# A change to a kernel

A Trainium2 kernel in Tile for eight cores. Each change is traced through the code before it is run; then its result is given, and at the end why.

## The inputs

From the reference program:

~~~python
D_MODEL = 1024
BATCH = 1
SEQ = 512
DEPTH = 2
N_MIXERS = 2
N_A = (DEPTH + 1) // 2
N_B = DEPTH // 2
D_RNN = 1280
LRU_BLOCKS = 16
LRU_BLOCK_W = D_RNN // LRU_BLOCKS
LRU_C = 8.0
LRU_CONV_W = 4
ATTN_GROUPS = ((128, 1), (512, 4), (2048, 16))
N_GROUPS = len(ATTN_GROUPS)
N_HEADS = 16
HEAD_DIM = D_MODEL // N_HEADS
D_ATTN = N_HEADS * HEAD_DIM
D_FF = 2816
FF_CONV_W = 3
LN_EPS = 1e-5
DN_ALPHA = (2 * DEPTH) ** 0.25
DN_BETA = (8 * DEPTH) ** -0.25
NEG = -1e30
kernel_name = "hybrid_rglru_dilated_attn_encoder"
_drawn_inputs = setup_float32
def setup_float32(seed: int = 0) -> dict:
    key = jax.random.key(0)
    ks = jax.random.split(key, 20)
    f32 = jnp.float32
    nrm = lambda k, shape, scale: jax.random.normal(k, shape, f32) * scale
    u = jax.random.uniform(ks[9], (N_A, 2, D_RNN), f32, 0.9, 0.999)
    a0 = u ** (1.0 / LRU_C)
    return {
        "x": jax.random.normal(ks[0], (BATCH, SEQ, D_MODEL), f32),
        "ln_g": 1.0 + nrm(ks[1], (DEPTH, 2, D_MODEL), 0.02),
        "ln_b": nrm(ks[2], (DEPTH, 2, D_MODEL), 0.02),
        "rg_w_in": nrm(ks[3], (N_A, D_MODEL, 2 * D_RNN), D_MODEL ** -0.5),
        "rg_conv_w": nrm(ks[4], (N_A, LRU_CONV_W, D_RNN), LRU_CONV_W ** -0.5),
        "rg_conv_b": nrm(ks[5], (N_A, D_RNN), 0.01),
        "rg_w_a": nrm(ks[6], (N_A, 2, LRU_BLOCKS, LRU_BLOCK_W, LRU_BLOCK_W), LRU_BLOCK_W ** -0.5),
        "rg_b_a": nrm(ks[7], (N_A, 2, D_RNN), 0.01),
        "rg_w_x": nrm(ks[8], (N_A, 2, LRU_BLOCKS, LRU_BLOCK_W, LRU_BLOCK_W), LRU_BLOCK_W ** -0.5),
        "rg_b_x": nrm(ks[10], (N_A, 2, D_RNN), 0.01),
        "rg_lam": jnp.log(a0) - jnp.log1p(-a0),
        "rg_w_out": nrm(ks[11], (N_A, D_RNN, D_MODEL), DN_BETA * D_RNN ** -0.5),
        "at_w_qkv": nrm(ks[12], (N_B, D_MODEL, N_GROUPS * 3 * D_ATTN), D_MODEL ** -0.5),
        "at_w_o": nrm(ks[13], (N_B, D_ATTN, D_MODEL), DN_BETA * D_ATTN ** -0.5),
        "ff_w_up": nrm(ks[14], (DEPTH, D_MODEL, 2 * D_FF), D_MODEL ** -0.5),
        "ff_conv_w": nrm(ks[15], (DEPTH, FF_CONV_W, D_FF), FF_CONV_W ** -0.5),
        "ff_conv_b": nrm(ks[16], (DEPTH, D_FF), 0.01),
        "ff_w_down": nrm(ks[17], (DEPTH, D_FF, D_MODEL), DN_BETA * D_FF ** -0.5),
    }
def setup_float32(seed=0):
    import zlib
    import numpy as np
    out = dict(_drawn_inputs(seed))
    spreads = {}
    factors = {'rg_conv_b': 2.672, 'rg_b_a': 64.0, 'rg_b_x': 64.0, 'ff_conv_b': 8.0}
    for name, (base, spread) in spreads.items():
        noise = np.random.default_rng([zlib.crc32(name.encode()), seed]).standard_normal(out[name].shape)
        drawn = base * np.exp(spread * noise) if base else spread * noise
        out[name] = __import__('jax').numpy.asarray(drawn.astype(out[name].dtype))
    for name, factor in factors.items():
        out[name] = (out[name] * factor).astype(out[name].dtype)
    return out
def setup_inputs():
    return {k: jnp.asarray(v).astype(jnp.bfloat16) for k, v in setup_float32(0).items()}
~~~

## The kernel

This version passes the check below. Parts that the changes do not touch are left out, as marked.

~~~python
import numpy as np
from concourse import mybir
import concourse.bass as bass
AF = mybir.ActivationFunctionType
ALU = mybir.AluOpType
AX = mybir.AxisListType
BF = mybir.dt.bfloat16
F32 = mybir.dt.float32
ALPHA = 4.0 ** 0.25
EPS = 1e-5
BIG = 1e30
NH = 2
M = 64 // NH
NQ = 128 // M
CW = 1024 // NQ
HS = 512 // NH
TW = (128, 128, 96)
def input_shard_spec():
    a = ("core_a", "core_b", "hbm")
    return {
        "rg_conv_w": (None, None, a),
        "rg_conv_b": (None, a),
# ... lines 23 to 30 left out
def _tables():
    p = np.arange(128)
    pm = ((p[:, None] % M) == (p[None, :] % M)) / float(NQ)
    c = np.arange(256)
    d0 = np.abs(p[:, None] - (c[None, :] - 64)).astype(np.float64)
    d0 = np.where(d0 <= 64, d0, BIG)
    a = np.abs(p[:, None] - p[None, :])
    d1 = np.where(a <= 64, 4.0 * a, BIG)
    d2 = np.where(a % 4 == 0, 4.0 * a, BIG)
    e1 = (p[:, None] % 32) == np.arange(32)[None, :]
    e2 = (p[:, None] // 4) == np.arange(32)[None, :]
    el = (p[:, None] // 32) == np.arange(4)[None, :]
    er = (p[:, None] % 4) == np.arange(4)[None, :]
    b16 = np.concatenate([d0, d1, d2, e1, e2, el, er], axis=1)
    sl = np.exp2(-8.0 * np.arange(1, 17, dtype=np.float32) / 16).astype(np.float32)
# ... lines 46 to 50 left out
def kernel(tc, ins, outs):
    nc = tc.nc
    V, A, P, T, SY = nc.vector, nc.scalar, nc.gpsimd, nc.tensor, nc.sync
# ... lines 54 to 57 left out
    sc_d = nc.inline_tensor(sc_np, name="tsc")
    cst = tc.sbuf_pool(name="cst", bufs=1)
    big = tc.sbuf_pool(name="big", bufs=5)
    work = tc.sbuf_pool(name="work", bufs=2)
    psm = tc.psum_pool(name="psm", bufs=5)
    psz = tc.psum_pool(name="psz", bufs=2)
    pst = tc.psum_pool(name="pst", bufs=1)
    with cst as cp, big as bp, work as wp, psm as pm, psz as pz, pst as pt:
        rgp_cm = tc.sbuf_pool(name="rgp", bufs=1)
        rp = rgp_cm.__enter__()
        xrp_cm = tc.sbuf_pool(name="xrp", bufs=1)
        xp = xrp_cm.__enter__()
        pid = SY.partition_id()
        xr = xp.tile([128, 4, 1024], BF, name="xr")
        xsrc = ins["x"][0].rearrange("(t p) d -> p t d", p=128)
        wrm = cp.tile([128, 256], BF, name="wrm")
        V.memset(wrm[:], 0.0)
        identt = cp.tile([128, 128], BF, name="ident")
        P.memset(identt[:], 0.0)
        P.affine_select(out=identt[:], in_=identt[:], compare_op=ALU.not_equal, fill=1.0, base=0,
                        pattern=[[-1, 128]], channel_multiplier=1)
        ident = identt[:]
        tin = pt.tile([128, 512], F32, name="tin")
        def gate(inst, on):
            tc.add_manual_dep(inst.ins, on.ins.name,
                              mybir.DependencyInfo(mybir.DependencyClass.Sync, mybir.DependencyReason.DATA), reason="pacing")
        def order(inst, on):
            tc.add_manual_dep(inst.ins, on.ins.name,
                              mybir.DependencyInfo(mybir.DependencyClass.NoSync, mybir.DependencyReason.DATA), reason="order")
        def warm(n, src=None):
            for _ in range(n):
                w = wrm if src is None else src
                k = w.shape[0]
                T.matmul(tin[:, 256:512], lhsT=wrm[0:k, 0:128], rhs=w[:, 0:256], start=False, stop=True, skip_group_check=True)
        for t in (0, 2):
            A.dma_start(out=xr[:, t:t + 2, :], in_=xsrc[:, t:t + 2, :])
        win = rp.tile([128, 8, 2, 160], BF, name="win")
        wsrc = ins["rg_w_in"][0].rearrange("(k p) (g c) -> p k g c", p=128, g=2)
        for g in (1, 0):
            SY.dma_start(out=win[:, :, g, :], in_=wsrc[:, :, g, bass.ds(pid * 160, 160)])
        V.memset(tin[:], 0.0)
        warm(14)
        wA = rp.tile([128, 2, 2, 160], BF, name="wA")
        wB = rp.tile([32, 2, 2, 160], BF, name="wB")
        P.memset(wA[:], 0.0)
        P.memset(wB[:, :, :, 0:80], 0.0)
        for gi, nm in enumerate(("rg_w_a", "rg_w_x")):
            src = ins[nm][0].rearrange("d n c e -> n c d e")
            SY.dma_start(out=wA[0:80, gi, :, 0:80], in_=src[0])
            SY.dma_start(out=wA[80:128, gi, :, 80:160], in_=src[1, 0:48])
            SY.dma_start(out=wB[:, gi, :, 80:160], in_=src[1, 48:80])
        prg = cp.tile([11, 192], BF, name="prg")
        A.dma_start(out=prg[0:4, 0:160], in_=ins["rg_conv_w"][0])
        A.dma_start(out=prg[4:5, 0:160], in_=ins["rg_conv_b"][:, :])
        A.dma_start(out=prg[5:7, 0:160], in_=ins["rg_b_a"][0])
        A.dma_start(out=prg[7:9, 0:160], in_=ins["rg_b_x"][0])
        A.dma_start(out=prg[9:11, 0:160], in_=ins["rg_lam"][0])
        pff = cp.tile([8, 352], BF, name="pff")
        A.dma_start(out=pff[0:6, :], in_=ins["ff_conv_w"].rearrange("l k c -> (l k) c"))
        A.dma_start(out=pff[6:8, :], in_=ins["ff_conv_b"][:, :])
        pmt = cp.tile([128, 128], F32, name="pmt")
        A.dma_start(out=pmt[:], in_=pm_d[:])
        scs = cp.tile([128, 2], F32, name="scs")
        SY.dma_start(out=scs[:], in_=sc_d[bass.ds(pid, 1)].rearrange("r p c -> (r p) c"))
        wout = []
        for b in range(2):
            w = bp.tile([128, 8, 1024], BF, name=f"wout{b}", tag="w16")
            wsr = ins["rg_w_out"][0].rearrange("(r c) n -> c r n", c=160)
            SY.dma_start(out=w[0:(128, 32)[b]], in_=wsr[(0, 128)[b]:(128, 160)[b]])
            wout.append(w)
        grow = cp.tile([128, 4, CW], BF, name="grow")
        brow = cp.tile([128, 4, CW], BF, name="brow")
        for q in range(NQ):
            for dst, nm in ((grow, "ln_g"), (brow, "ln_b")):
                src = ins[nm].rearrange("i j c -> (i j) c")[:, q * CW:(q + 1) * CW]
                SY.dma_start(out=dst[q * M:(q + 1) * M, :, :], in_=src.unsqueeze(0).broadcast_to([M, 4, CW]))
        xot = cp.tile([128, NH, CW], BF, name="xot")
# ... lines 135 to 138 left out
        wup = []
        wdn = []
        usr = [ins["ff_w_up"][l].rearrange("(k p) (g c) -> p k g c", p=128, g=2) for l in range(2)]
        dsr = [ins["ff_w_down"][l].rearrange("(r c) n -> c r n", c=352) for l in range(2)]
        def load(out, src, on):
            dm = SY.dma_start(out=out, in_=src)
            if on is not None:
                gate(dm, on)
        def load_up(l, on=None):
            w = cp.tile([128, 8, 2, 352], BF, name=f"wup{l}", tag="wup")
            for g in (1, 0):
                load(w[:, :, g, :], usr[l][:, :, g, bass.ds(pid * 352, 352)], on)
            wup.append(w)
        def load_dn(l, t, hf, on=None):
            if hf == 0:
                wdn[l].append(bp.tile([128, 8, 1024], BF, name=f"wdn{l}{t}", tag="w16"))
            w = wdn[l][t]
            load(w[0:TW[t], hf * 4:hf * 4 + 4, :], dsr[l][t * 128:t * 128 + TW[t], hf * 4:hf * 4 + 4, :], on)
        load_up(0)
        wdn += [[], []]
        load_dn(0, 0, 0)
        load_dn(0, 0, 1)
        load_dn(0, 1, 0)
        tb = cp.tile([128, NB16], BF, name="tb")
        e1, e2 = tb[:, 512:544], tb[:, 544:576]
        el, er = tb[:, 576:580], tb[:, 580:584]
        epsr = cp.tile([128, 2], F32, name="epsr")
        P.memset(epsr[:, 0:1], 0.0)
        P.memset(epsr[:, 1:2], EPS)
        def ctile(shape, name, dt=BF):
            return cp.tile(shape, dt, name=name)
        xT = [[ctile([128, 8, HS], f"xT{s}_{h}") for h in range(NH)] for s in range(2)]
        xT.append(xT[0])
        yR = [ctile([128, 8, 2, M], f"yR{h}") for h in range(NH)]
        hR = [[ctile([128, 8, 3, M], f"hR{l}_{h}") for h in range(NH)] for l in range(2)]
# ... lines 174 to 176 left out
        hS0 = [ctile([128, 8, 3, M], f"hS_{h}") for h in range(NH)]
        hS = [hS0, hS0]
        oS = [ctile([128, 8, M], f"oS{h}") for h in range(NH)]
        xS = [[ctile([128, 8, M], f"xS{s}_{h}") for h in range(NH)] for s in range(3)]
        fS = [ctile([128, CW], f"fS{h}") for h in range(NH)]
        for l in range(1):
            for h in range(NH):
                P.memset(hS[l][h][96:128, :, 2, :], 0.0)
                for p0 in (32, 64, 96):
                    P.memset(yS[h][p0:p0 + 32, :, 1, :], 0.0)
        shared = [t[:] for g in (xT[0], xT[1], yR, hR[0], hR[1], oR) for t in g]
        def tr_ps():
            return pm.tile([128, 1024], BF, name="trp", tag="mm")
        xT0 = rp.tile([128, 8, 512], BF, name="xT0")
        for t in range(4):
            pp = tr_ps()
            for k in range(8):
                T.transpose(pp[:, k * 128:(k + 1) * 128], xr[:, t, k * 128:(k + 1) * 128], ident)
            pv = pp[:].rearrange("p (k n) -> p k n", k=8)
            V.tensor_copy(xT0[:, 0:5, t * 128:(t + 1) * 128], pv[:, 0:5, :])
            A.copy(xT0[:, 5:8, t * 128:(t + 1) * 128], pv[:, 5:8, :])
        xrp_cm.__exit__(None, None, None)
        prt = cp.tile([128, 2, 16], F32, name="prt")
        V.tensor_copy(prg[:, 160:192], prg[:, 128:160])
        pp = tr_ps()
        T.transpose(pp[:, 0:11], prg[:, 0:128], ident[0:11, 0:11])
        T.transpose(pp[0:64, 16:27], prg[:, 128:192], ident[0:11, 0:11])
        V.tensor_copy(prt[:, 0, 0:11], pp[:, 0:11])
        V.tensor_copy(prt[0:64, 1, 0:11], pp[0:64, 16:27])
        fft = cp.tile([128, 3, 8], F32, name="fft")
        pp = tr_ps()
        for t in range(3):
            T.transpose(pp[0:TW[t], t * 8:t * 8 + 8], pff[:, t * 128:t * 128 + TW[t]], ident[0:8, 0:8])
        V.tensor_copy(fft[:, 0:2, :], pp[:, 0:16].rearrange("p (b c) -> p b c", b=2))
        V.tensor_copy(fft[0:96, 2, :], pp[0:96, 16:24])
        pu3 = cp.tile([128, 3, 3], F32, name="pu3")
        V.memset(pu3[:, 2, :], 0.0)
        V.tensor_copy(pu3[:, 0, :], prt[:, 0, 5:11:2])
        V.tensor_copy(pu3[:, 1, :], prt[:, 0, 6:11:2])
        V.tensor_copy(pu3[0:32, 2, :], prt[0:32, 1, 5:11:2])
        V.tensor_copy(pu3[32:64, 2, :], prt[32:64, 1, 6:11:2])
        hb = cp.tile([128, 3, 2], F32, name="hb")
        kk = cp.tile([128, 3], F32, name="kk")
        nkk = cp.tile([128, 3], F32, name="nkk")
        V.tensor_scalar(out=nkk[:], in0=pu3[:, :, 2], scalar1=-1.0, scalar2=0.0, op0=ALU.mult, op1=ALU.add)
        A.activation(out=kk[:], in_=nkk[:], func=AF.Softplus)
        V.tensor_scalar(out=nkk[:], in0=kk[:], scalar1=4.0, scalar2=0.0, op0=ALU.mult, op1=ALU.add)
        V.tensor_scalar(out=kk[:], in0=kk[:], scalar1=-4.0, scalar2=0.0, op0=ALU.mult, op1=ALU.add)
        V.tensor_scalar(out=hb[:], in0=pu3[:, :, 0:2], scalar1=0.5, scalar2=0.0, op0=ALU.mult, op1=ALU.add)
        dgA = rp.tile([128, 4, 128], BF, name="dgA")
        dgB = rp.tile([32, 4, 32], BF, name="dgB")
        for k in range(4):
            V.tensor_scalar(out=dgA[:, k, :], in0=ident, scalar1=prt[:, 0, k:k + 1], scalar2=0.0, op0=ALU.mult, op1=ALU.add)
            V.tensor_scalar(out=dgB[:, k, :], in0=ident[0:32, 0:32], scalar1=prt[0:32, 1, k:k + 1], scalar2=0.0,
                            op0=ALU.mult, op1=ALU.add)
        mhalf = cp.tile([128, 1], F32, name="mhalf")
        P.memset(mhalf[:], -0.5)
        res = []
        for h in range(NH):
            r0 = cp.tile([128, CW], BF, name=f"res0_{h}")
            P.tensor_scalar(out=r0[:], in0=xo[h], scalar1=ALPHA, scalar2=0.0, op0=ALU.mult, op1=ALU.add)
            res.append(r0)
        def mmtile():
            return pm.tile([128, 512], F32, name="mmt", tag="mm")
        with tc.collective(replica_groups=[list(range(8))], shared_outs=shared, sems=8 * NH) as cc, \
                tc.manual_schedule(engines={mybir.EngineType.PE, mybir.EngineType.SP}):
            sems = list(cc.sems)
            def a2a(dst, src, pat):
                s = sems.pop()
                inc = cc.remote_dma_broadcast_einops(dst[:], src[:], remote_sem=s, rearrange=pat)
                cc.wait_inc(s, inc, acquire=[dst[:]])
            def allg(dst, src, pat):
                s = sems.pop()
                inc = cc.remote_dma_broadcast_einops(dst, src, remote_sem=s, repeat=pat)
                cc.wait_inc(s, inc, acquire=[dst])
            rtp_cm = tc.sbuf_pool(name="rtp", bufs=1, reuse_waits="tile")
            rtp = rtp_cm.__enter__()
            def inproj(ps, g, c0, n):
                for k in range(8):
                    T.matmul(ps, lhsT=win[:, k, g, c0:c0 + n], rhs=xT0[:, k, :], start=(k == 0), stop=(k == 7))
            urs = []
            for c0, n in ((0, 128), (128, 32)):
                pu = mmtile()
                inproj(pu[0:n, :], 1, c0, n)
                ur = rtp.tile([n, 516], BF, name=f"ur{c0}")
                P.memset(ur[:, 0:2], 0.0)
                P.memset(ur[:, 514:516], 0.0)
                V.tensor_copy(ur[:, 2:514], pu[0:n, :])
                urs.append(ur)
            pc = mmtile()
            for k in range(4):
                T.matmul(pc[:], lhsT=dgA[:, k, :], rhs=urs[0][:, k:k + 512], start=(k == 0), stop=(k == 3))
            uA = rtp.tile([128, 512], BF, name="uA")
            V.tensor_scalar(out=uA[:], in0=pc[:], scalar1=prt[:, 0, 4:5], scalar2=0.0, op0=ALU.add, op1=ALU.add)
            pc = mmtile()
            for k in range(4):
                T.matmul(pc[0:32, :], lhsT=dgB[:, k, :], rhs=urs[1][:, k:k + 512], start=(k == 0), stop=(k == 3))
            for k in range(4):
                T.matmul(pc[32:64, :], lhsT=dgB[:, k, :], rhs=urs[1][:, k:k + 512][:, ::-1], start=(k == 0), stop=(k == 3),
                         tile_position=(0, 32))
            uB = rtp.tile([64, 512], BF, name="uB")
            V.tensor_scalar(out=uB[:], in0=pc[0:64, :], scalar1=prt[0:64, 1, 4:5], scalar2=0.0, op0=ALU.add, op1=ALU.add)
            us = (uA, uA, uB)
            NP = (128, 128, 64)
            gp = {}
            for key in ((0, 0), (0, 1), (1, 0), (1, 1)):
                gp[key] = mmtile()
                T.matmul(gp[key][:], lhsT=wA[:, key[1], key[0], 0:128], rhs=uA[:], start=True, stop=False)
            for key in ((0, 0), (0, 1), (1, 0), (1, 1)):
                T.matmul(gp[key][:], lhsT=wB[:, key[1], key[0], 0:128], rhs=uB[0:32, :], start=False, stop=True)
            def gates(u, gi):
                if u < 2:
                    return gp[u, gi]
                ps = mmtile()
                T.matmul(ps[0:32, :], lhsT=wA[:, gi, 0, 128:160], rhs=uA[:], start=True, stop=False)
                T.matmul(ps[0:32, :], lhsT=wB[:, gi, 0, 128:160], rhs=uB[0:32, :], start=False, stop=True)
                T.matmul(ps[32:64, :], lhsT=wB[:, gi, 1, 128:160], rhs=uB[0:32, ::-1], start=True, stop=False, tile_position=(0, 32))
                T.matmul(ps[32:64, :], lhsT=wA[:, gi, 1, 128:160], rhs=uA[:, ::-1], start=False, stop=True, tile_position=(0, 32))
                return ps
            aas, qs, ius = [], [], []
            for u in range(3):
                n = NP[u]
                pa, px = gates(u, 0), gates(u, 1)
                t1 = rtp.tile([128, 512], F32, name=f"ta{u}", tag="ta", bufs=2)
                A.activation(out=t1[0:n], in_=pa[0:n, :], func=AF.Tanh, scale=0.5, bias=hb[0:n, u, 0:1])
                t2 = rtp.tile([128, 512], BF, name=f"ti{u}", tag="ti", bufs=2)
                A.activation(out=t2[0:n], in_=px[0:n, :], func=AF.Tanh, scale=0.5, bias=hb[0:n, u, 1:2])
                a_ = rtp.tile([n, 512], F32, name=f"aa{u}")
                A.activation(out=a_[:], in_=t1[0:n], func=AF.Exp, scale=kk[0:n, u:u + 1], bias=kk[0:n, u:u + 1])
                th_ = rtp.tile([128, 512], BF, name=f"th{u}", tag="th", bufs=2)
                A.activation(out=th_[0:n], in_=t1[0:n], func=AF.Tanh, scale=nkk[0:n, u:u + 1], bias=nkk[0:n, u:u + 1])
                a2_ = rtp.tile([128, 512], BF, name=f"a2{u}", tag="a2", bufs=2)
                P.tensor_tensor(out=a2_[0:n], in0=a_[:], in1=a_[:], op=ALU.mult)
                q_ = rtp.tile([n, 512], BF, name=f"q{u}")
                V.scalar_tensor_tensor(out=q_[:], in0=a2_[0:n], scalar=1.0, in1=th_[0:n], op0=ALU.add, op1=ALU.mult)
                iu = rtp.tile([n, 512], BF, name=f"iu{u}")
                V.scalar_tensor_tensor(out=iu[:], in0=t2[0:n], scalar=1.0, in1=us[u][0:n], op0=ALU.add, op1=ALU.mult)
                aas.append(a_)
                qs.append(q_)
                ius.append(iu)
            gps = []
            for b, (c0, n) in enumerate(((0, 128), (128, 32))):
                pg = pz.tile([128, 512], F32, name="z", tag="z")
# ... lines 320 to 324 left out
            for b, n in enumerate((128, 32)):
                g = rtp.tile([n, 512], BF, name=f"gl{b}")
# ... lines 327 to 329 left out
            for u in range(3):
                V.tensor_tensor(out=ius[u][:], in0=ius[u][:], in1=qs[u][:], op=ALU.mult)
                t = rtp.tile([NP[u], 512], BF, name=f"hs{u}")
# ... lines 333 to 337 left out
            hB = rtp.tile([32, 512], BF, name="hB")
# ... lines 339 to 351 left out
            def proj(z, lts, rhs_fn, rs, firsts):
                T.matmul(z[:, 0:CW], lhsT=ident, rhs=rs[:], start=True, stop=False, skip_group_check=True)
                n = len(lts)
                for j, lt in enumerate(lts):
                    for q in range(NQ):
                        m = T.matmul(z[q * M:(q + 1) * M, 0:CW], lhsT=lt, rhs=rhs_fn(j, q), start=False, stop=(j == n - 1),
                                     tile_position=(0, q * M), skip_group_check=True)
                        if not firsts:
                            firsts.append(m)
                    yield
            def lnorm(h, z, s):
                bs = wp.tile([128, 6], F32, name="bs")
                st = wp.tile([128, 2], F32, name="st")
# ... lines 365 to 370 left out
                ms = wp.tile([128, 2], F32, name="ms")
                V.tensor_tensor(out=ms[:], in0=pstat[:, 0:2], in1=epsr[:], op=ALU.add)
                var = wp.tile([128, 1], F32, name="var")
                V.scalar_tensor_tensor(out=var[:], in0=ms[:, 0:1], scalar=ms[:, 0:1], in1=ms[:, 1:2], op0=ALU.mult, op1=ALU.subtract)
                V.tensor_scalar(out=var[:], in0=var[:], scalar1=-1.0, scalar2=EPS, op0=ALU.mult, op1=ALU.max)
                rstd = wp.tile([128, 1], F32, name="rstd")
                P.tensor_tensor(out=rstd[:], in0=var[:], in1=mhalf[:], op=ALU.pow)
                zg = wp.tile([128, CW], F32, name="zg")
                V.scalar_tensor_tensor(out=zg[:], in0=z[:, 0:CW], scalar=ms[:, 0:1], in1=grow[:, s, :], op0=ALU.subtract, op1=ALU.mult)
                xn = fS[h] if s == 3 else wp.tile([128, CW], BF, name="xn")
# ... lines 381 to 393 left out
                V.tensor_copy(xS[s][h][:].rearrange("p (q t) i -> p t q i", t=nt),
                              pp[:, 0:nt * 128].rearrange("p (t q i) -> p t q i", t=nt, q=NQ))
                allg(xT[s][h][:].rearrange("p k (r n) -> p k r n", r=8), xS[s][h][:], "R p k n -> S p k R n")
                rn = cp.tile([128, CW], BF, name=f"res{s + 1}_{h}", tag=f"res_{h}", bufs=2)
                P.tensor_scalar(out=rn[:], in0=xn[:], scalar1=ALPHA, scalar2=0.0, op0=ALU.mult, op1=ALU.add)
                res[h] = rn
                yield
            def run(g, n=1000):
                for _ in range(n):
                    if next(g, g) is g:
                        return
            def mix(lts, rhs_fn, s, b1, b2, hook=None):
                zs = [pz.tile([128, 512], F32, name=f"z{s}{h}", tag="z") for h in range(NH)]
                f0, f1 = [], []
                run(proj(zs[0], lts[0], rhs_fn, res[0], f0))
                if hook:
                    hook("dnA", f0[0])
                l0 = lnorm(0, zs[0], s)
                next(l0)
                p1 = proj(zs[1], lts[1], rhs_fn, res[1], f1)
                run(p1, b1)
                next(l0)
                run(p1, b2)
                run(l0)
                run(p1)
                if hook:
                    hook("dnB", f1[0])
                l1 = lnorm(1, zs[1], s)
                next(l1)
                warm(3)
                next(l1)
                warm(9)
                run(l1)
                if s < 3:
                    warm(2)
            def hook_rg(at, on):
                if at == "dnA":
                    load_dn(0, 1, 1, on)
                    load_dn(0, 2, 0, on)
            mix([[yR[h][0:(128, 32)[b], r, b, :] for b in range(2) for r in range(8)] for h in range(NH)],
                lambda j, q: wout[j // 8][0:(128, 32)[j // 8], j % 8, q * CW:(q + 1) * CW], 0, 3, 5, hook_rg)
            def ffn(l, s, hook):
                xin = xT[s]
                gsb = [cp.tile([128, 516], BF, name=f"gsb{l}_{t}", tag=f"gsb{t}") for t in range(3)]
                for t in range(3):
                    P.memset(gsb[t][:, 0:2], 0.0)
                    P.memset(gsb[t][:, 514:516], 0.0)
                def up(h):
                    pss = []
                    for t in range(3):
                        w = TW[t]
                        ps = mmtile()
                        for g in (1, 0):
                            for k in range(8):
                                m = T.matmul(ps[0:w, g * 256:(g + 1) * 256], lhsT=wup[l][:, k, g, t * 128:t * 128 + w],
                                             rhs=xin[h][:, k, :], start=(k == 0), stop=(k == 7))
                                if t == 0 and g == 1 and k == 0:
                                    hook("up" + "AB"[h], m)
                        A.copy(gsb[t][0:w, 2 + h * HS:2 + (h + 1) * HS], ps[0:w, 256:512])
                        pss.append(ps)
                    return pss
                def act(h, pss):
                    for t in range(3):
                        w, ps, gs = TW[t], pss[t], gsb[t]
                        c0 = 2 + h * HS
                        acc = wp.tile([128, HS], F32, name="acc")
                        A.activation(out=acc[0:w], in_=ps[0:w, 256:512], func=AF.Identity,
                                     scale=fft[0:w, t, l * 3 + 1:l * 3 + 2], bias=fft[0:w, t, 6 + l:7 + l])
                        V.scalar_tensor_tensor(out=acc[0:w], in0=gs[0:w, c0 - 1:c0 - 1 + HS], scalar=fft[0:w, t, l * 3:l * 3 + 1],
                                               in1=acc[0:w], op0=ALU.mult, op1=ALU.add)
                        V.scalar_tensor_tensor(out=acc[0:w], in0=gs[0:w, c0 + 1:c0 + 1 + HS], scalar=fft[0:w, t, l * 3 + 2:l * 3 + 3],
                                               in1=acc[0:w], op0=ALU.mult, op1=ALU.add)
                        ge = wp.tile([128, HS], BF, name="ge")
                        A.activation(out=ge[0:w], in_=acc[0:w], func=AF.Gelu_apprx_tanh)
                        V.tensor_tensor(out=hS[l][h][0:w, :, t, :], in0=ps[0:w, 0:256].rearrange("p (s i) -> p s i", s=8),
                                        in1=ge[0:w].rearrange("p (s i) -> p s i", s=8), op=ALU.mult)
                    a2a(hR[l][h], hS[l][h], "R p S t n -> S p R t n")
                psA = up(0)
                for t in range(3):
                    w = TW[t]
                    ph = tin[:, 8 + t:9 + t]
                    for k in range(8):
                        T.matmul(ph[0:w, 0:1], lhsT=wup[l][:, k, 1, t * 128:t * 128 + w],
                                 rhs=xin[1][:, k, 0:1], start=(k == 0), stop=(k == 7))
                    V.tensor_copy(gsb[t][0:w, 2 + HS:3 + HS], ph[0:w, 0:1])
                act(0, psA)
                psB = up(1)
                act(1, psB)
                warm(6)
                mix([[hR[l][h][0:TW[t], r, t, :] for r in range(8) for t in range(3)] for h in range(NH)],
                    lambda j, q: wdn[l][j % 3][0:TW[j % 3], j // 3, q * CW:(q + 1) * CW], 2 * l + 1, 0, 12, hook)
            atp_cm = tc.sbuf_pool(name="atp", bufs=1, reuse_waits="tile")
            ap_ = atp_cm.__enter__()
            wqkv = ap_.tile([128, 8, 9, 128], BF, name="wqkv")
            qsrc = ins["at_w_qkv"][0].rearrange("(k p) (j c) -> p k j c", p=128, j=9)
            def load_qkv(js, on):
                for j in js:
                    load(wqkv[:, :, j, :], qsrc[:, :, j, bass.ds(pid * 128, 128)], on)
            wo = bp.tile([128, 8, 1024], BF, name="wo", tag="w16")
            osrc = ins["at_w_o"][0].rearrange("(r p) n -> p r n", p=128)
            def hook0(at, on):
                if at == "upA":
                    load_dn(0, 2, 1, on)
                    load_qkv((0, 1), on)
                elif at == "upB":
                    load_qkv((3, 4, 6), on)
                elif at == "dnA":
                    load_qkv((7, 2), on)
                else:
                    load(tb[:], b16_d[:], on)
                    load_qkv((5,), on)
            def hook1(at, on):
                if at == "upA":
                    load_dn(1, 2, 1, on)
# ... lines 508 to 510 left out
            def qk_mm(g, which, h):
                if h == 0:
                    qk[g, which] = mmtile()
                for k in range(8):
                    m = T.matmul(qk[g, which][:, h * HS:(h + 1) * HS], lhsT=wqkv[:, k, g * 3 + which, :], rhs=x2[h][:, k, :],
                                 start=(k == 0), stop=(k == 7))
                return m
            def qk_ev(g, which):
                ps = qk[g, which]
                t = ap_.tile([128, 512], BF, name=f"qk{g}{which}")
                if g == 0:
                    o_ap, i_ap = t[:], ps[:]
                else:
                    o_ap = t[:].rearrange("p (r a) -> p a r", r=4)
                    i_ap = ps[:].rearrange("p (a r) -> p a r", r=4)
                qk[g, which] = t
                return V.tensor_copy(o_ap, i_ap) if which else A.copy(o_ap, i_ap)
# ... lines 528 to 532 left out
            x2c = ap_.tile([128, 8, 512], BF, name="x2c")
# ... lines 534 to 556 left out
            va = ap_.tile([128, 12, 4, 64], BF, name="va")
            P.memset(va[:, :, 1:3, :], 1.0)
            bias = cp.tile([128, 2, 512], F32, name="bias")
            for hd in range(2):
                P.tensor_scalar(out=bias[:, hd, :], in0=tb[:, 0:512], scalar1=scs[:, hd:hd + 1], scalar2=0.0, op0=ALU.mult, op1=ALU.add)
            s32 = bp.tile([128, 2, 8, 256], F32, name="s32", tag="w16")
            pr = ap_.tile([128, 2, 8, 256], BF, name="pr")
            mx = ap_.tile([128, 2, 8], F32, name="mx")
            nmx = ap_.tile([128, 2, 8], F32, name="nmx")
            def band(t):
                return (64 if t == 0 else 0), (192 if t == 3 else 256)
            def values_band():
                ps = pz.tile([128, 512], F32, name="vb", tag="z")
                for m in range(3):
                    for k in range(8):
                        T.matmul(ps[:, m * 128:(m + 1) * 128], lhsT=x2c[:, k, m * 128 + 64:m * 128 + 192], rhs=wqkv[:, k, 2, :],
                                 start=(k == 0), stop=(k == 7))
                for p0, c0 in ((0, 448), (64, 0)):
                    for k in range(8):
                        T.matmul(ps[p0:p0 + 64, 384:512], lhsT=x2c[:, k, c0:c0 + 64], rhs=wqkv[:, k, 2, :], start=(k == 0), stop=(k == 7),
                                 tile_position=(0, p0))
                A.copy(va[:, 0:4, 0::3, :], ps[:].rearrange("p (m c d) -> p m c d", m=4, c=2))
            def values_dil(r):
                ps = pz.tile([128, 512], F32, name=f"v{r}", tag="z")
                for k in range(8):
                    T.matmul(ps[:, 0:256], lhsT=x2c[:, k, r::4], rhs=wqkv[:, k, 5::3, :], start=(k == 0), stop=(k == 7))
                A.copy(va[:].rearrange("p (g r) c d -> p g r c d", g=3)[:, 1:3, r, 0::3, :],
                       ps[:, 0:256].rearrange("p (g c d) -> p g c d", g=2, c=2))
# ... lines 585 to 603 left out
            def joint_max(hd):
                mb = ap_.tile([128, 8], BF, name="mb", bufs=2)
                V.tensor_scalar(out=mb[:], in0=mx[:, hd, :], scalar1=-1.0, scalar2=0.0, op0=ALU.mult, op1=ALU.add)
                ra = ap_.tile([128, 32, 4], BF, name="ra", bufs=2)
                V.tensor_tensor(out=ra[:], in0=e1.unsqueeze(2).broadcast_to([128, 32, 4]),
                                in1=mb[:, 4:8].unsqueeze(1).broadcast_to([128, 32, 4]), op=ALU.mult)
                rb = ap_.tile([128, 4, 32], BF, name="rb", bufs=2)
# ... lines 611 to 619 left out
            def prob_t(hd):
                out = []
                for u in range(2):
                    pp = tr_ps()
                    for i in range(8):
                        t, sd = 4 * u + i // 2, i % 2
                        if t == 0 and sd == 0:
                            T.transpose(pp[64:128, 0:128], pr[:, hd, 0, 64:128], ident, tile_position=(0, 64))
                        elif t == 3 and sd == 1:
                            T.transpose(pp[0:64, i * 128:(i + 1) * 128], pr[:, hd, 3, 128:192], ident)
                        else:
                            T.transpose(pp[:, i * 128:(i + 1) * 128], pr[:, hd, t, sd * 128:(sd + 1) * 128], ident)
                    pT = ap_.tile([128, 1024], BF, name=f"pT{hd}{u}", tag=f"pT{u}")
                    if u == 0:
                        P.memset(pT[0:64, 0:128], 0.0)
                        P.memset(pT[64:128, 896:1024], 0.0)
                        V.tensor_copy(pT[:, 128:896], pp[:, 128:896])
                        A.copy(pT[64:128, 0:128], pp[64:128, 0:128])
                        A.copy(pT[0:64, 896:1024], pp[0:64, 896:1024])
                    else:
                        V.tensor_copy(pT[:], pp[:])
                    out.append(pT)
                return out
            def attend(hd, pTs):
                ops = pz.tile([128, 512], F32, name=f"o{hd}", tag="z")
                def vh(i):
                    return va[:, i, 2 * hd:2 * hd + 2, :].rearrange("p c d -> p (c d)")
# ... lines 647 to 653 left out
                for r in range(4):
                    for g in range(2):
                        T.matmul(ops[:, r:512:4], lhsT=vh(4 + 4 * g + r), rhs=pTs[1][:, (2 * r + g) * 128:(2 * r + g + 1) * 128],
                                 start=False, stop=(g == 1), skip_group_check=True)
                vs, ds_ = (slice(0, 64), slice(64, 128)) if hd == 0 else (slice(64, 128), slice(0, 64))
                ld = ap_.tile([128, 512], F32, name="ld")
                order(A.activation(out=ld[vs, :], in_=ops[ds_, :], func=AF.Ln), pl)
                rc = ap_.tile([128, 512], F32, name="rc")
                A.activation(out=rc[vs, :], in_=ld[vs, :], func=AF.Exp, scale=-1.0)
                for h in range(NH):
                    V.tensor_tensor(out=oS[h][vs], in0=ops[vs, h * HS:(h + 1) * HS].rearrange("p (s i) -> p s i", s=8),
                                    in1=rc[vs, h * HS:(h + 1) * HS].rearrange("p (s i) -> p s i", s=8), op=ALU.mult)
            scores(0)
            values_band()
# ... lines 668 to 676 left out
            pT1 = prob_t(1)
            attend(1, pT1)
            for h in range(NH):
                a2a(oR[h], oS[h], "R p S n -> S p R n")
            warm(14)
            mix([[oR[h][:, r, :] for r in range(8)] for h in range(NH)],
                lambda j, q: wo[:, j, q * CW:(q + 1) * CW], 2, 6, 2)
            atp_cm.__exit__(None, None, None)
            ffn(1, 2, hook1)
~~~

## The check

Each version is built for the chip and then run in the instruction-level simulator with its race detector on. The run must end, and the outputs must be finite and agree with the reference within bounds. A version can fail by a data race, a semaphore race, a deadlock, NaN or inf, wrong values, a read of memory that it has not written, or a refusal by the build. The simulator fills memory that was never written with NaN and refuses most reads of bytes that still belong to an earlier tile. Tile gives a tile its slot at its first write; tiles of one tag take their slots in the order in which the code first writes them, while other ready work may be reordered; a deadlock over slots is found when the kernel is built.

## Change 1, to the kernel above

~~~diff
--- before.py
+++ after.py
@@ -67,7 +67,6 @@
         rp = rgp_cm.__enter__()
         xrp_cm = tc.sbuf_pool(name="xrp", bufs=1)
         xp = xrp_cm.__enter__()
-        pid = SY.partition_id()
         xr = xp.tile([128, 4, 1024], BF, name="xr")
         xsrc = ins["x"][0].rearrange("(t p) d -> p t d", p=128)
         wrm = cp.tile([128, 256], BF, name="wrm")
@@ -90,7 +89,8 @@
                 k = w.shape[0]
                 T.matmul(tin[:, 256:512], lhsT=wrm[0:k, 0:128], rhs=w[:, 0:256], start=False, stop=True, skip_group_check=True)
         for t in (0, 2):
-            A.dma_start(out=xr[:, t:t + 2, :], in_=xsrc[:, t:t + 2, :])
+            SY.dma_start(out=xr[:, t:t + 2, :], in_=xsrc[:, t:t + 2, :])
+        pid = SY.partition_id()
         win = rp.tile([128, 8, 2, 160], BF, name="win")
         wsrc = ins["rg_w_in"][0].rearrange("(k p) (g c) -> p k g c", p=128, g=2)
         for g in (1, 0):
@@ -188,6 +188,8 @@
         def tr_ps():
             return pm.tile([128, 1024], BF, name="trp", tag="mm")
         xT0 = rp.tile([128, 8, 512], BF, name="xT0")
+        ms1 = tc.manual_schedule(engines={mybir.EngineType.PE, mybir.EngineType.DVE})
+        ms1.__enter__()
         for t in range(4):
             pp = tr_ps()
             for k in range(8):
@@ -195,40 +197,8 @@
             pv = pp[:].rearrange("p (k n) -> p k n", k=8)
             V.tensor_copy(xT0[:, 0:5, t * 128:(t + 1) * 128], pv[:, 0:5, :])
             A.copy(xT0[:, 5:8, t * 128:(t + 1) * 128], pv[:, 5:8, :])
+        ms1.__exit__(None, None, None)
         xrp_cm.__exit__(None, None, None)
-        prt = cp.tile([128, 2, 16], F32, name="prt")
-        V.tensor_copy(prg[:, 160:192], prg[:, 128:160])
-        pp = tr_ps()
-        T.transpose(pp[:, 0:11], prg[:, 0:128], ident[0:11, 0:11])
-        T.transpose(pp[0:64, 16:27], prg[:, 128:192], ident[0:11, 0:11])
-        V.tensor_copy(prt[:, 0, 0:11], pp[:, 0:11])
-        V.tensor_copy(prt[0:64, 1, 0:11], pp[0:64, 16:27])
-        fft = cp.tile([128, 3, 8], F32, name="fft")
-        pp = tr_ps()
-        for t in range(3):
-            T.transpose(pp[0:TW[t], t * 8:t * 8 + 8], pff[:, t * 128:t * 128 + TW[t]], ident[0:8, 0:8])
-        V.tensor_copy(fft[:, 0:2, :], pp[:, 0:16].rearrange("p (b c) -> p b c", b=2))
-        V.tensor_copy(fft[0:96, 2, :], pp[0:96, 16:24])
-        pu3 = cp.tile([128, 3, 3], F32, name="pu3")
-        V.memset(pu3[:, 2, :], 0.0)
-        V.tensor_copy(pu3[:, 0, :], prt[:, 0, 5:11:2])
-        V.tensor_copy(pu3[:, 1, :], prt[:, 0, 6:11:2])
-        V.tensor_copy(pu3[0:32, 2, :], prt[0:32, 1, 5:11:2])
-        V.tensor_copy(pu3[32:64, 2, :], prt[32:64, 1, 6:11:2])
-        hb = cp.tile([128, 3, 2], F32, name="hb")
-        kk = cp.tile([128, 3], F32, name="kk")
-        nkk = cp.tile([128, 3], F32, name="nkk")
-        V.tensor_scalar(out=nkk[:], in0=pu3[:, :, 2], scalar1=-1.0, scalar2=0.0, op0=ALU.mult, op1=ALU.add)
-        A.activation(out=kk[:], in_=nkk[:], func=AF.Softplus)
-        V.tensor_scalar(out=nkk[:], in0=kk[:], scalar1=4.0, scalar2=0.0, op0=ALU.mult, op1=ALU.add)
-        V.tensor_scalar(out=kk[:], in0=kk[:], scalar1=-4.0, scalar2=0.0, op0=ALU.mult, op1=ALU.add)
-        V.tensor_scalar(out=hb[:], in0=pu3[:, :, 0:2], scalar1=0.5, scalar2=0.0, op0=ALU.mult, op1=ALU.add)
-        dgA = rp.tile([128, 4, 128], BF, name="dgA")
-        dgB = rp.tile([32, 4, 32], BF, name="dgB")
-        for k in range(4):
-            V.tensor_scalar(out=dgA[:, k, :], in0=ident, scalar1=prt[:, 0, k:k + 1], scalar2=0.0, op0=ALU.mult, op1=ALU.add)
-            V.tensor_scalar(out=dgB[:, k, :], in0=ident[0:32, 0:32], scalar1=prt[0:32, 1, k:k + 1], scalar2=0.0,
-                            op0=ALU.mult, op1=ALU.add)
         mhalf = cp.tile([128, 1], F32, name="mhalf")
         P.memset(mhalf[:], -0.5)
         res = []
@@ -254,15 +224,52 @@
             def inproj(ps, g, c0, n):
                 for k in range(8):
                     T.matmul(ps, lhsT=win[:, k, g, c0:c0 + n], rhs=xT0[:, k, :], start=(k == 0), stop=(k == 7))
-            urs = []
+            ms2 = tc.manual_schedule(engines={mybir.EngineType.DVE})
+            ms2.__enter__()
+            urs, pus = [], []
             for c0, n in ((0, 128), (128, 32)):
-                pu = mmtile()
-                inproj(pu[0:n, :], 1, c0, n)
+                pus.append(mmtile())
                 ur = rtp.tile([n, 516], BF, name=f"ur{c0}")
                 P.memset(ur[:, 0:2], 0.0)
                 P.memset(ur[:, 514:516], 0.0)
-                V.tensor_copy(ur[:, 2:514], pu[0:n, :])
                 urs.append(ur)
+            inproj(pus[0][:], 1, 0, 128)
+            prt = cp.tile([128, 2, 16], F32, name="prt")
+            V.tensor_copy(prg[:, 160:192], prg[:, 128:160])
+            pp = tr_ps()
+            T.transpose(pp[:, 0:11], prg[:, 0:128], ident[0:11, 0:11])
+            T.transpose(pp[0:64, 16:27], prg[:, 128:192], ident[0:11, 0:11])
+            V.tensor_copy(prt[:, 0, 0:11], pp[:, 0:11])
+            V.tensor_copy(prt[0:64, 1, 0:11], pp[0:64, 16:27])
+            fft = cp.tile([128, 3, 8], F32, name="fft")
+            pp = tr_ps()
+            for t in range(3):
+                T.transpose(pp[0:TW[t], t * 8:t * 8 + 8], pff[:, t * 128:t * 128 + TW[t]], ident[0:8, 0:8])
+            V.tensor_copy(fft[:, 0:2, :], pp[:, 0:16].rearrange("p (b c) -> p b c", b=2))
+            V.tensor_copy(fft[0:96, 2, :], pp[0:96, 16:24])
+            pu3 = cp.tile([128, 3, 3], F32, name="pu3")
+            V.memset(pu3[:, 2, :], 0.0)
+            V.tensor_copy(pu3[:, 0, :], prt[:, 0, 5:11:2])
+            V.tensor_copy(pu3[:, 1, :], prt[:, 0, 6:11:2])
+            V.tensor_copy(pu3[0:32, 2, :], prt[0:32, 1, 5:11:2])
+            V.tensor_copy(pu3[32:64, 2, :], prt[32:64, 1, 6:11:2])
+            hb = cp.tile([128, 3, 2], F32, name="hb")
+            kk = cp.tile([128, 3], F32, name="kk")
+            nkk = cp.tile([128, 3], F32, name="nkk")
+            V.tensor_scalar(out=nkk[:], in0=pu3[:, :, 2], scalar1=-1.0, scalar2=0.0, op0=ALU.mult, op1=ALU.add)
+            A.activation(out=kk[:], in_=nkk[:], func=AF.Softplus)
+            V.tensor_scalar(out=nkk[:], in0=kk[:], scalar1=4.0, scalar2=0.0, op0=ALU.mult, op1=ALU.add)
+            V.tensor_scalar(out=kk[:], in0=kk[:], scalar1=-4.0, scalar2=0.0, op0=ALU.mult, op1=ALU.add)
+            V.tensor_scalar(out=hb[:], in0=pu3[:, :, 0:2], scalar1=0.5, scalar2=0.0, op0=ALU.mult, op1=ALU.add)
+            dgA = rp.tile([128, 4, 128], BF, name="dgA")
+            dgB = rp.tile([32, 4, 32], BF, name="dgB")
+            for k in range(4):
+                V.tensor_scalar(out=dgA[:, k, :], in0=ident, scalar1=prt[:, 0, k:k + 1], scalar2=0.0, op0=ALU.mult, op1=ALU.add)
+                V.tensor_scalar(out=dgB[:, k, :], in0=ident[0:32, 0:32], scalar1=prt[0:32, 1, k:k + 1], scalar2=0.0,
+                                op0=ALU.mult, op1=ALU.add)
+            V.tensor_copy(urs[0][:, 2:514], pus[0][:])
+            inproj(pus[1][0:32, :], 1, 128, 32)
+            V.tensor_copy(urs[1][:, 2:514], pus[1][0:32, :])
             pc = mmtile()
             for k in range(4):
                 T.matmul(pc[:], lhsT=dgA[:, k, :], rhs=urs[0][:, k:k + 512], start=(k == 0), stop=(k == 3))
@@ -276,6 +283,7 @@
                          tile_position=(0, 32))
             uB = rtp.tile([64, 512], BF, name="uB")
             V.tensor_scalar(out=uB[:], in0=pc[0:64, :], scalar1=prt[0:64, 1, 4:5], scalar2=0.0, op0=ALU.add, op1=ALU.add)
+            ms2.__exit__(None, None, None)
             us = (uA, uA, uB)
             NP = (128, 128, 64)
             gp = {}
@@ -431,7 +439,7 @@
                     load_dn(0, 1, 1, on)
                     load_dn(0, 2, 0, on)
             mix([[yR[h][0:(128, 32)[b], r, b, :] for b in range(2) for r in range(8)] for h in range(NH)],
-                lambda j, q: wout[j // 8][0:(128, 32)[j // 8], j % 8, q * CW:(q + 1) * CW], 0, 3, 5, hook_rg)
+                lambda j, q: wout[j // 8][0:(128, 32)[j // 8], j % 8, q * CW:(q + 1) * CW], 0, 5, 11, hook_rg)
             def ffn(l, s, hook):
                 xin = xT[s]
                 gsb = [cp.tile([128, 516], BF, name=f"gsb{l}_{t}", tag=f"gsb{t}") for t in range(3)]
@@ -452,36 +460,49 @@
                         A.copy(gsb[t][0:w, 2 + h * HS:2 + (h + 1) * HS], ps[0:w, 256:512])
                         pss.append(ps)
                     return pss
-                def act(h, pss):
+                def act(h, pss, halo=None):
+                    n = HS if halo is None else HS - 1
+                    c0 = 2 + h * HS
+                    acc = wp.tile([128, 3, HS], F32, name="acc", bufs=1)
+                    ge = wp.tile([128, 3, HS], BF, name="ge", bufs=1)
+                    def right(t, a, b):
+                        w = TW[t]
+                        V.scalar_tensor_tensor(out=acc[0:w, t, a:b], in0=gsb[t][0:w, c0 + 1 + a:c0 + 1 + b], scalar=fft[0:w, t, l * 3 + 2:l * 3 + 3],
+                                               in1=acc[0:w, t, a:b], op0=ALU.mult, op1=ALU.add)
                     for t in range(3):
-                        w, ps, gs = TW[t], pss[t], gsb[t]
-                        c0 = 2 + h * HS
-                        acc = wp.tile([128, HS], F32, name="acc")
-                        A.activation(out=acc[0:w], in_=ps[0:w, 256:512], func=AF.Identity,
+                        w, gs = TW[t], gsb[t]
+                        A.activation(out=acc[0:w, t, :], in_=pss[t][0:w, 256:512], func=AF.Identity,
                                      scale=fft[0:w, t, l * 3 + 1:l * 3 + 2], bias=fft[0:w, t, 6 + l:7 + l])
-                        V.scalar_tensor_tensor(out=acc[0:w], in0=gs[0:w, c0 - 1:c0 - 1 + HS], scalar=fft[0:w, t, l * 3:l * 3 + 1],
-                                               in1=acc[0:w], op0=ALU.mult, op1=ALU.add)
-                        V.scalar_tensor_tensor(out=acc[0:w], in0=gs[0:w, c0 + 1:c0 + 1 + HS], scalar=fft[0:w, t, l * 3 + 2:l * 3 + 3],
-                                               in1=acc[0:w], op0=ALU.mult, op1=ALU.add)
-                        ge = wp.tile([128, HS], BF, name="ge")
-                        A.activation(out=ge[0:w], in_=acc[0:w], func=AF.Gelu_apprx_tanh)
-                        V.tensor_tensor(out=hS[l][h][0:w, :, t, :], in0=ps[0:w, 0:256].rearrange("p (s i) -> p s i", s=8),
-                                        in1=ge[0:w].rearrange("p (s i) -> p s i", s=8), op=ALU.mult)
+                        V.scalar_tensor_tensor(out=acc[0:w, t, :], in0=gs[0:w, c0 - 1:c0 - 1 + HS], scalar=fft[0:w, t, l * 3:l * 3 + 1],
+                                               in1=acc[0:w, t, :], op0=ALU.mult, op1=ALU.add)
+                        right(t, 0, n)
+                        A.activation(out=ge[0:w, t, 0:n], in_=acc[0:w, t, 0:n], func=AF.Gelu_apprx_tanh)
+                    if halo:
+                        halo()
+                        for t in range(3):
+                            right(t, n, HS)
+                        A.activation(out=ge[:, 0:2, n:HS], in_=acc[:, 0:2, n:HS], func=AF.Gelu_apprx_tanh)
+                        A.activation(out=ge[0:96, 2, n:HS], in_=acc[0:96, 2, n:HS], func=AF.Gelu_apprx_tanh)
+                    for t in range(3):
+                        w = TW[t]
+                        V.tensor_tensor(out=hS[l][h][0:w, :, t, :], in0=pss[t][0:w, 0:256].rearrange("p (s i) -> p s i", s=8),
+                                        in1=ge[0:w, t, :].rearrange("p (s i) -> p s i", s=8), op=ALU.mult)
                     a2a(hR[l][h], hS[l][h], "R p S t n -> S p R t n")
+                def halo():
+                    for t in range(3):
+                        w = TW[t]
+                        ph = tin[:, 8 + t:9 + t]
+                        for k in range(8):
+                            T.matmul(ph[0:w, 0:1], lhsT=wup[l][:, k, 1, t * 128:t * 128 + w],
+                                     rhs=xin[1][:, k, 0:1], start=(k == 0), stop=(k == 7))
+                        V.tensor_copy(gsb[t][0:w, 2 + HS:3 + HS], ph[0:w, 0:1])
                 psA = up(0)
-                for t in range(3):
-                    w = TW[t]
-                    ph = tin[:, 8 + t:9 + t]
-                    for k in range(8):
-                        T.matmul(ph[0:w, 0:1], lhsT=wup[l][:, k, 1, t * 128:t * 128 + w],
-                                 rhs=xin[1][:, k, 0:1], start=(k == 0), stop=(k == 7))
-                    V.tensor_copy(gsb[t][0:w, 2 + HS:3 + HS], ph[0:w, 0:1])
-                act(0, psA)
+                act(0, psA, halo)
                 psB = up(1)
                 act(1, psB)
                 warm(6)
                 mix([[hR[l][h][0:TW[t], r, t, :] for r in range(8) for t in range(3)] for h in range(NH)],
-                    lambda j, q: wdn[l][j % 3][0:TW[j % 3], j // 3, q * CW:(q + 1) * CW], 2 * l + 1, 0, 12, hook)
+                    lambda j, q: wdn[l][j % 3][0:TW[j % 3], j // 3, q * CW:(q + 1) * CW], 2 * l + 1, 0, 4, hook)
             atp_cm = tc.sbuf_pool(name="atp", bufs=1, reuse_waits="tile")
             ap_ = atp_cm.__enter__()
             wqkv = ap_.tile([128, 8, 9, 128], BF, name="wqkv")
@@ -680,6 +701,6 @@
                 a2a(oR[h], oS[h], "R p S n -> S p R n")
             warm(14)
             mix([[oR[h][:, r, :] for r in range(8)] for h in range(NH)],
-                lambda j, q: wo[:, j, q * CW:(q + 1) * CW], 2, 6, 2)
+                lambda j, q: wo[:, j, q * CW:(q + 1) * CW], 2, 8, 0)
             atp_cm.__exit__(None, None, None)
             ffn(1, 2, hook1)
~~~

### Trace

1. Hunks in order.
 - `pid` moves below the two `xr` loads, which go from the A queue to SY.
 - `ms1`, a manual schedule of PE and DVE, wraps the four input transposes (`pm`, tag "mm", 5 slots).
 - The parameter block (`prt`, `fft`, `pu3`, `hb`, `kk`, `nkk`, `dgA`, `dgB`) moves into the collective, between `inproj(pus[0]...)` and the `urs[0]` copy, under `ms2` (DVE). `ms2` closes after `uB`.
 - `mix` splits become (5, 11), (0, 4) and (8, 0).
 - `act` gets `acc` [128,3,256] F32 and `ge` [128,3,256] BF, both bufs=1. The last column of half 0 is delayed until `halo()`, which takes over the old halo code.

2. `pid`. Its first reader is the `win` load, `bass.ds(pid * 160, 160)`, below the new position. Later readers (`scs`, `load_up`, `load_qkv`) come after that. The `xr` loads use no `pid`, and a plain load is legal from SY. `xr` is still written whole: t=0 gives 0:2, t=2 gives 2:4.

3. `ms1`. Trip t=0: eight transposes into one `pp`, then the V copy takes k 0:5 and the A copy takes 5:8. Trip t=3 takes the fourth slot. PE never waits on a later DVE item, because each copy depends only on the transposes before it. `wrm` and `tin` are set by V earlier, outside the block. No cycle.

4. Moved block: does any reader now precede its writer? `dgA` is first read by the conv matmul after `inproj(pus[1])`; `dgB` by the next group; `prt[:, 0, 4:5]` by `uA`. Outside the block, `hb`, `kk` and `nkk` are first read in the gates loop after `ms2`, and `fft` in `ffn`. Between the old and new places stand `mhalf`, the `r0` tiles (Pool reading `xo` and `ALPHA`), the helpers, the openings of the collective, of `rtp` and of `ms2`, the loop that makes `pus` and the `ur` tiles with their Pool memsets, and `inproj(pus[0]...)`. None reads a moved name. All names keep their spelling.

5. PSUM slots in that stretch. `pus.append(mmtile())` runs twice before the `pp` tiles, but slots go at first write: `pus[0]`, `pp`, `pp`, `pus[1]`, `pc`, `pc`. After the four input tiles, `pus[0]` takes the fifth slot and the two `pp` take the slots of input tiles 0 and 1, which their copies free.
 PE order: inproj 0, transposes, inproj 1, conv A, conv B. DVE order: `prt`, `fft`, `pu3`, `nkk`, `hb`, diagonals, `urs[0]`, `urs[1]`, `uA`, `uB`. Does an early DVE item need a late PE item? `prt` needs the transposes, which need `prg[:, 160:192]`, DVE's first item here. `urs[1]` needs inproj 1, which precedes the convolutions. `uA` needs conv A, which needs `dgA` and `urs[0]`, both earlier on DVE. Acyclic.
 The ACT Softplus sits between two DVE writes: it reads `nkk` and writes `kk`; the next DVE op reads `kk` and overwrites `nkk`. Tile orders this, and ACT needs nothing later from DVE.

6. `ms2` sits inside an outer manual schedule of PE and SP. The Trainium skill does not say how nesting is treated. The engine sets are disjoint, and the dependencies above hold whether PE keeps program order or not. Some builder risk remains.

7. `ur` halos: Pool writes columns 0:2 and 514:516, V writes 2:514, so all 516 columns are written before conv reads `k:k + 512` with k up to 3 (columns 3..514).

8. `mix` splits. `proj` yields once per `lt`. Site 0 has 16: run 5, `next(l0)`, run 11, leaving only the generator's end. Sites 1 and 3 have 24: 0, then 4, then `run(l0)`, then `run(p1)` issues the other 20. Site 2 has 8: run 8, then `range(0)` does nothing, and the last `run(p1)` ends it. All accumulating matmuls are issued before `lnorm(1, ...)`. `next(l0)` counts are unchanged. Both halves' receives are issued before `mix`, so no matmul waits on a send placed after it.

9. `act` indices with HS=256, half 0: `n` = 255, `c0` = 2. `right(t, 0, 255)` reads gsb columns 3..257, all written by `up(0)` (2..257). The left tap reads 1..256; column 1 is a Pool memset. `halo()` writes column 258, and `right(t, 255, 256)` reads exactly 258. Half 1: `halo` is None, `n` = 256, `c0` = 258; left reads 257..512, right reads 259..514, with 514 memset. Each column gets each tap once.

10. Unwritten bytes? `acc` and `ge` partitions 96..127 of t=2 are never written. The tail Gelu uses `[:, 0:2, n:HS]` for t=0,1 (widths 128) and `[0:96, 2, ...]` for t=2. The product reads `ge[0:w, t, :]`: columns 0..254 from the first Gelu, 255 from the tail. Nothing unwritten is read. Operands start at partition 0, and F32 and BF views are element-aligned.

11. Waits moved with the halo. PE order stays up(0), halo, up(1), as the old code also had the halo matmuls after `up(0)`, and `act` has no other PE work. In `tin` the same columns 8..10 are written with `start=True`, at the same PE place relative to `warm`.
 `up(1)` overwrites gsb column 258 with `A.copy`; it must follow `right(t, 255, 256)` and the halo copy. Both are tile accesses written earlier in code, so Tile makes it wait.

12. Could slots deadlock? psA holds three "mm" slots until the products, now after the halo. `up(1)` takes two free slots at once; its third waits for psA[0]'s readers. Those need the halo matmuls, which PE issues before `up(1)`, and `xin[1]`, whose gather every core issued in `run(l1)` earlier. `acc` with bufs=1: half 1's first write waits for half 0's Gelus and taps, none of which needs `up(1)`. No cycle.

13. Space. `acc` goes from 2·1024 to 3072 bytes and `ge` from 2·512 to 1536, so the growth is 1536 bytes per partition. Printed and inferred tiles in the attention phase, padded to 32: `cst` about 66,592, `big` 81,920, `work` about 8,000, `atp` about 56,512. That is about 213,024 against roughly 212,992 (the Trainium skill gives about 208 KiB as usable).
 This includes inferred tiles (`oR`, `yS`), and omits any tile in the hidden lines of `lnorm`, `scores`, `attend` and others, so it cannot be closed to the byte. The skill's limit is itself approximate, and the omitted tiles already count against the passing version. A refusal is a real possibility, not a derived fact.

14. Weighing. Dataflow, slot order, halo columns and written bytes all close. The riskiest new access is the tap on gsb column 258, closed by `halo()` running before `right(t, n, HS)`. Open points are the tight space and the nested schedule. The forecast is a pass; a build refusal for space is the leading alternative.

Verdict before the run: it passes the check (chance of passing: 66 in 100).

### Result

The version was refused by the build.

~~~text
ValueError: Not enough space for pool "atp" with 55.1875 kb per partition, max_allocated=0 in MemoryType.SB. There was 55 kb per partition left
Pool allocated at kernel.py:569
~~~

## Trying a fix

Step 13 found it: `acc` and `ge` grow `work` by 1536 bytes; `atp` needs 55.1875 kb, 55 kb is left, so 192 bytes are missing. Only column 255 of `acc` must outlive the loop: rotate `acc` again and keep that column apart, leaving `ge` whole.

~~~diff
--- before.py
+++ after.py
@@ -464,24 +464,27 @@
                     n = HS if halo is None else HS - 1
                     c0 = 2 + h * HS
-                    acc = wp.tile([128, 3, HS], F32, name="acc", bufs=1)
+                    tl = wp.tile([128, 3, 1], F32, name="tl", bufs=1) if halo else None
                     ge = wp.tile([128, 3, HS], BF, name="ge", bufs=1)
-                    def right(t, a, b):
+                    def right(t, o, a, b):
                         w = TW[t]
-                        V.scalar_tensor_tensor(out=acc[0:w, t, a:b], in0=gsb[t][0:w, c0 + 1 + a:c0 + 1 + b], scalar=fft[0:w, t, l * 3 + 2:l * 3 + 3],
-                                               in1=acc[0:w, t, a:b], op0=ALU.mult, op1=ALU.add)
+                        V.scalar_tensor_tensor(out=o, in0=gsb[t][0:w, c0 + 1 + a:c0 + 1 + b], scalar=fft[0:w, t, l * 3 + 2:l * 3 + 3],
+                                               in1=o, op0=ALU.mult, op1=ALU.add)
                     for t in range(3):
                         w, gs = TW[t], gsb[t]
-                        A.activation(out=acc[0:w, t, :], in_=pss[t][0:w, 256:512], func=AF.Identity,
+                        acc = wp.tile([128, HS], F32, name="acc")
+                        A.activation(out=acc[0:w], in_=pss[t][0:w, 256:512], func=AF.Identity,
                                      scale=fft[0:w, t, l * 3 + 1:l * 3 + 2], bias=fft[0:w, t, 6 + l:7 + l])
-                        V.scalar_tensor_tensor(out=acc[0:w, t, :], in0=gs[0:w, c0 - 1:c0 - 1 + HS], scalar=fft[0:w, t, l * 3:l * 3 + 1],
-                                               in1=acc[0:w, t, :], op0=ALU.mult, op1=ALU.add)
-                        right(t, 0, n)
-                        A.activation(out=ge[0:w, t, 0:n], in_=acc[0:w, t, 0:n], func=AF.Gelu_apprx_tanh)
+                        V.scalar_tensor_tensor(out=acc[0:w], in0=gs[0:w, c0 - 1:c0 - 1 + HS], scalar=fft[0:w, t, l * 3:l * 3 + 1],
+                                               in1=acc[0:w], op0=ALU.mult, op1=ALU.add)
+                        right(t, acc[0:w, 0:n], 0, n)
+                        A.activation(out=ge[0:w, t, 0:n], in_=acc[0:w, 0:n], func=AF.Gelu_apprx_tanh)
+                        if halo:
+                            V.tensor_copy(tl[0:w, t, :], acc[0:w, n:HS])
                     if halo:
                         halo()
                         for t in range(3):
-                            right(t, n, HS)
-                        A.activation(out=ge[:, 0:2, n:HS], in_=acc[:, 0:2, n:HS], func=AF.Gelu_apprx_tanh)
-                        A.activation(out=ge[0:96, 2, n:HS], in_=acc[0:96, 2, n:HS], func=AF.Gelu_apprx_tanh)
+                            right(t, tl[0:TW[t], t, :], n, HS)
+                        A.activation(out=ge[:, 0:2, n:HS], in_=tl[:, 0:2, :], func=AF.Gelu_apprx_tanh)
+                        A.activation(out=ge[0:96, 2, n:HS], in_=tl[0:96, 2, :], func=AF.Gelu_apprx_tanh)
                     for t in range(3):
                         w = TW[t]
~~~

Two `acc` slots take 2048 bytes, `ge` 1536 and `tl` 32 padded: 3616 instead of 4608, so 992 bytes return where 192 were missing. `tl` holds an exact F32 copy taken after the left tap; its unwritten partitions are never read. The rotating `acc` waits only for reads that need no halo. The nested manual schedules could still hide a second fault, but their dependencies are acyclic. Chance of passing: 86 in 100.

The patched version passed the check.

The pass confirms that the tiles now fit, and that the nested schedules and the moved block hold in this check; the patched version was not run on a chip. The patch cures the fault. The delayed last column, the late products and the wide `ge` stay. It gives up the full-width `acc`: three small copies into `tl` are added, and the third `acc` waits for the first one's readers.

## Why change 1 failed

A pool must fit in what the open pools leave; the message itself shows that rule. Dropping to `bufs=1` saved nothing, since each single slot is three tiles wide where two slots stood before. The passing version had 57,856 bytes left for `atp`, a slack of 1,344. That slack protected these lines and was less than the growth. The patch grows `work` by only 544 bytes.

On a chip. The build refuses this version, so no program exists and nothing reaches a chip.

The trace in hindsight. Step 13 visited the place and turned away. It added up 213,024 bytes against 212,992, already 32 over, then said the sum "cannot be closed to the byte" and that the omitted tiles "already count against the passing version". The second remark decides nothing: what matters is whether the passing version's slack exceeds the growth.

By the trace's own figures the passing version took 213,024 − 1,536 = 211,488 bytes, a slack of 1,504 below the growth of 1,536. Any tile the sum omitted could only shrink it further. The sum therefore pointed to a refusal by the build, yet step 14 ranked a pass above it.

The figure for the pools beside `atp`, 156,512, and the 55 kb that the message gives as left put the limit at about 212,800, below the 212,992 of the trace. The nested schedule of step 6 was no fault: the patched version keeps it and passes.

To carry over. When a change widens tiles, adds tiles or adds slots in a pool that stays open beside a nearly full one, compare the growth in bytes, slots included, with the slack of the passing version. A sum that already exceeds the limit while tiles are still missing from it is evidence for a refusal, not an open question.
